# A change to a kernel

A Trainium2 kernel in Tile. Each change is traced through the code before it is run; then its result is given, and at the end why.

## The inputs

From the reference program:

~~~python
D_MODEL = 1024
BATCH = 1
SEQ = 2048
DEPTH = 1
D_MIX = D_MODEL
HEAD_DIM = 64
RWKV_WIDTH = D_MIX // 2
SB_WIDTH = D_MIX - RWKV_WIDTH
RWKV_HEADS = RWKV_WIDTH // HEAD_DIM
SB_HEADS = SB_WIDTH // HEAD_DIM
DECAY_LORA = 64
ICLR_LORA = 64
SHIFT_COLS = 3 * RWKV_WIDTH + DECAY_LORA + ICLR_LORA
RWKV_COLS = SHIFT_COLS + RWKV_WIDTH
SB_COLS = 4 * SB_WIDTH
IN_COLS = RWKV_COLS + SB_COLS
Q_BLOCK = 128
NORM_EPS = 1e-6
GN_EPS = 64e-5
kernel_name = "hymba_rwkv7_stickbreaking_adaln"
_drawn_inputs = setup_inputs
def setup_inputs(seed: int = 0) -> dict:
    key = jax.random.key(seed)
    ks = jax.random.split(key, 20)
    nrm = lambda k, shape, s: s * jax.random.normal(k, shape, jnp.float32)
    return {
        "x": nrm(ks[0], (BATCH, SEQ, D_MODEL), 1.0),
        "c": nrm(ks[1], (BATCH, D_MODEL), 1.0),
        "norm_g": 1.0 + nrm(ks[2], (DEPTH, D_MODEL), 0.05),
        "ada_w": nrm(ks[3], (DEPTH, D_MODEL, 3 * D_MODEL), 0.5 * D_MODEL ** -0.5),
        "ada_b": nrm(ks[4], (DEPTH, 3 * D_MODEL), 0.02),
        "w_in": nrm(ks[5], (DEPTH, D_MODEL, IN_COLS), D_MODEL ** -0.5),
        "w_out": nrm(ks[6], (DEPTH, D_MIX, D_MODEL), D_MIX ** -0.5),
        "tshift_mu": jax.random.uniform(ks[7], (DEPTH, SHIFT_COLS), jnp.float32),
        "decay_w0": jax.random.uniform(ks[8], (DEPTH, RWKV_WIDTH), jnp.float32, minval=-4.0, maxval=1.0),
        "decay_w2": nrm(ks[9], (DEPTH, DECAY_LORA, RWKV_WIDTH), 0.5 * DECAY_LORA ** -0.5),
        "iclr_a0": nrm(ks[10], (DEPTH, RWKV_WIDTH), 0.5),
        "iclr_a2": nrm(ks[11], (DEPTH, ICLR_LORA, RWKV_WIDTH), 0.5 * ICLR_LORA ** -0.5),
        "k_k": 0.85 + nrm(ks[12], (DEPTH, RWKV_WIDTH), 0.05),
        "k_a": 1.0 + nrm(ks[13], (DEPTH, RWKV_WIDTH), 0.05),
        "r_k": nrm(ks[14], (DEPTH, RWKV_HEADS, HEAD_DIM), 0.1),
        "rwkv_ln_w": 1.0 + nrm(ks[15], (DEPTH, RWKV_WIDTH), 0.05),
        "rwkv_ln_b": nrm(ks[16], (DEPTH, RWKV_WIDTH), 0.02),
        "sb_norm_g": 1.0 + nrm(ks[17], (DEPTH, SB_WIDTH), 0.05),
        "final_g": 1.0 + nrm(ks[18], (D_MODEL,), 0.05),
    }
def setup_inputs(seed=0):
    import zlib
    import numpy as np
    out = dict(_drawn_inputs(seed))
    spreads = {}
    factors = {'norm_g': 2.99,
     'ada_b': 3.179,
     'decay_w2': 5.08,
     'k_k': 64.0,
     'k_a': 5.847,
     'rwkv_ln_w': 33.825,
     'rwkv_ln_b': 64.0,
     'sb_norm_g': 34.506}
    for name, (base, spread) in spreads.items():
        noise = np.random.default_rng([zlib.crc32(name.encode()), seed]).standard_normal(out[name].shape)
        drawn = base * np.exp(spread * noise) if base else spread * noise
        out[name] = __import__('jax').numpy.asarray(drawn.astype(out[name].dtype))
    for name, factor in factors.items():
        out[name] = (out[name] * factor).astype(out[name].dtype)
    return out
~~~

## The kernel

This version passes the check below. Parts that the changes do not touch are left out, as marked.

~~~python
import math
from contextlib import ExitStack, nullcontext
import concourse.bass as bass
from concourse import mybir
from concourse.masks import make_identity
F32 = mybir.dt.float32
F32R = mybir.dt.float32r
F16 = mybir.dt.float16
BF16 = mybir.dt.bfloat16
I32 = mybir.dt.int32
AF = mybir.ActivationFunctionType
ALU = mybir.AluOpType
# ... lines 13 to 15 left out
P = 128
D = 1024
# ... lines 18 to 20 left out
def _bc(ap, shape):
    return ap.to_broadcast(shape)
def _side(*jobs):
    jobs = [[g, 0.0, float(t)] for g, t in jobs]
# ... lines 25 to 33 left out
def _prio(tc, gen, off):
    while True:
        with tc.high_priority(off):
            try:
                c = next(gen)
            except StopIteration:
                return
        yield c
def _merge(*jobs):
    _run(_side(*jobs))
def _run(gen):
    for _ in gen:
        pass
class _Slots:
    def __init__(self, nc, base, words, used, bufs):
        self.nc, self.base, self.words, self.used, self.bufs = nc, base, words, used, bufs
        self.rings, self.made = {}, {}
    def tile(self, shape, dtype, name, tag=None, bufs=None):
        tag = tag or name
        n = self.bufs if bufs is None else bufs
        ring = self.rings.setdefault(tag, [[], 0])
        size = math.prod(shape[1:]) * (2 if dtype in (F16, BF16) else 4)
        if len(ring[0]) < n:
            ring[0].append(self.used[0])
            self.used[0] += -(-size // 32) * 32
            assert self.used[0] <= 4 * self.words
        o = ring[0][ring[1] % n]
        ring[1] += 1
        key = (o, str(dtype), tuple(shape))
        if key not in self.made:
            self.made[key] = self.nc.alloc_sbuf_tensor_at(f"kept_{name}{o}", shape, dtype, offset=self.base + o)
        t = self.made[key]
        return t[tuple(slice(None) for _ in shape)]
def trunk(nc, a, out):
    import concourse.tile as tile
    ctx = ExitStack()
    PE, V, A, G, DMA = nc.tensor, nc.vector, nc.scalar, nc.gpsimd, nc.sync
    S = a["x"].shape[1]
    NB = S // TB
# ... lines 73 to 79 stand in the diff
    def dram(name, shape):
        return nc.dram_tensor(name, shape, F32, kind="Internal").ap()
    stage = ExitStack()
    tc = stage.enter_context(tile.TileContext(nc, schedule_with_timeline_sim=True, name="attention"))
    sm = stage.enter_context(tc.tile_pool(name="small", bufs=2))
    pp = stage.enter_context(tc.tile_pool(name="ps", bufs=2, space=PSUM))
    NM = [2, 3, 2]
    def mm_ps(name="mm"):
        return pp.tile([P, TB], F32, tag="mm", bufs=NM[0], name=name)
    def z_ps(name="z"):
        return pp.tile([P, TB], F32, tag="z", bufs=NM[1], name=name)
    def tr_ps(name="tr"):
        return pp.tile([P, TB], F32, tag="tr", bufs=NM[2], name=name)
    def av_ps(name="av"):
        return pp.tile([P, TB], F32, tag="av", bufs=1, name=name)
    ident = cp.tile([P, P], F32, name="ident")
    make_identity(nc, ident)
    ones = cp.tile([P, P], F32, name="ones")
    G.memset(ones, 1.0)
    mhalf = cp.tile([P, 8], F32, name="mhalf")
    G.memset(mhalf, -0.5)
    id2 = cp.tile([P, 64], F32, name="id2")
    V.tensor_copy(out=id2[0:64], in_=ident[0:64, 0:64])
    V.tensor_copy(out=id2[64:128], in_=ident[64:128, 64:128])
    crow = cp.tile([8, P], F32, name="crow")
    DMA.dma_start(out=crow, in_=a["c"][0].rearrange("(r c) -> r c", c=P))
# ... lines 106 to 114 left out
    A.activation(out=cact, in_=cps[:, 0:8], func=AF.Sigmoid)
    V.tensor_tensor(out=cact, in0=cact, in1=cps[:, 0:8], op=ALU.mult)
# ... lines 117 to 121 left out
        A.dma_start(out=rows[r0:r0 + n], in_=src[0, off:off + n * P].rearrange("(r c) -> r c", c=P))
# ... lines 123 to 127 left out
    V.tensor_copy(out=pv, in_=pv_ps[:, 0:nrow])
# ... lines 129 to 131 left out
    V.tensor_scalar(out=w0h, in0=vec("w0", 4), scalar1=0.5, scalar2=None, op0=ALU.mult)
    a0h = cp.tile([P, 4], F32, name="a0h")
    V.tensor_scalar(out=a0h, in0=vec("a0", 4), scalar1=0.5, scalar2=None, op0=ALU.mult)
    kah = cp.tile([P, 4], F32, name="kah")
    V.tensor_scalar(out=kah, in0=vec("ka", 4), scalar1=0.5, scalar2=None, op0=ALU.mult)
    kam = cp.tile([P, 4], F32, name="kam")
    V.tensor_scalar(out=kam, in0=vec("ka", 4), scalar1=-0.5, scalar2=1.0, op0=ALU.mult, op1=ALU.add)
    nkk = cp.tile([P, 4], F32, name="nkk")
    V.tensor_scalar(out=nkk, in0=vec("kk", 4), scalar1=-1.0, scalar2=None, op0=ALU.mult)
    mu1 = cp.tile([P, 13], F32, name="mu1")
    V.tensor_scalar(out=mu1, in0=vec("mu", 13), scalar1=-1.0, scalar2=1.0, op0=ALU.mult, op1=ALU.add)
# ... lines 143 to 152 left out
    kp = sbk.enter_context(tc.tile_pool(name="kv", bufs=1))
    xctx = ExitStack()
    xp_ = xctx.enter_context(tc.tile_pool(name="xp", bufs=10))
# ... lines 156 to 158 left out
        DMA.dma_start(out=ad, in_=ada_w[k * P:(k + 1) * P, e * D:(e + 1) * D])
# ... lines 160 to 174 left out
    V.tensor_tensor(out=shift, in0=mod[:, 0:8], in1=vec("bsh", 8), op=ALU.add)
    gk = cp.tile([P, 8], F32, name="gk")
    V.tensor_tensor(out=gk, in0=mod[:, 8:16], in1=vec("bsc", 8), op=ALU.add)
    V.scalar_tensor_tensor(out=gk, in0=gk, scalar=1.0, in1=vec("ng", 8), op0=ALU.add, op1=ALU.mult)
    bnd = cp.tile([P, 8], F32, name="bnd")
    ash = cp.tile([P, 8], F32, name="ash")
    V.scalar_tensor_tensor(out=bnd, in0=gk, scalar=-1.0, in1=gk, op0=ALU.mult, op1=ALU.max)
    V.scalar_tensor_tensor(out=ash, in0=shift, scalar=-1.0, in1=shift, op0=ALU.mult, op1=ALU.max)
    V.scalar_tensor_tensor(out=bnd, in0=bnd, scalar=32.0, in1=ash, op0=ALU.mult, op1=ALU.add)
    V.tensor_scalar(out=bnd, in0=bnd, scalar1=1e-30, scalar2=None, op0=ALU.max)
    hsc = cp.tile([P, 8], F32, name="hsc")
    V.tensor_scalar(out=hsc.bitcast(I32), in0=bnd.bitcast(I32), scalar1=0x7F800000, scalar2=None,
                    op0=ALU.bitwise_and)
    his = cp.tile([P, 8], F32, name="his")
    V.tensor_scalar(out=his, in0=hsc, scalar1=2.0 ** -14, scalar2=None, op0=ALU.mult)
    V.reciprocal(out=hsc, in_=his)
    gs = cp.tile([P, 8], F32, name="gs")
    V.tensor_tensor(out=gs, in0=gk, in1=hsc, op=ALU.mult)
    shs = cp.tile([P, 8], F32, name="shs")
    V.tensor_tensor(out=shs, in0=shift, in1=hsc, op=ALU.mult)
# ... lines 195 to 199 left out
    V.tensor_copy(out=hm2, in_=hm[:, :, 0])
    xmask = cp.tile([P, 1, 2, 64], F32, name="xmask")
# ... lines 202 to 204 left out
    G.iota(pidx, pattern=[[0, 64]], base=0, channel_multiplier=1)
    G.iota(cidx, pattern=[[1, 64]], base=0, channel_multiplier=0)
    V.tensor_scalar(out=pidx, in0=pidx, scalar1=63, scalar2=None, op0=ALU.bitwise_and)
    V.tensor_tensor(out=xmask[:, 0, 0], in0=pidx, in1=cidx, op=ALU.is_lt)
    V.tensor_tensor(out=xmask[:, 0, 1], in0=pidx, in1=cidx, op=ALU.is_le)
    V.tensor_scalar(out=pidx, in0=pidx, scalar1=4, scalar2=None, op0=ALU.logical_shift_right)
    V.tensor_scalar(out=cidx, in0=cidx, scalar1=4, scalar2=None, op0=ALU.logical_shift_right)
    V.tensor_tensor(out=fmask[:, 0], in0=pidx, in1=cidx, op=ALU.not_equal)
    def make_h(b):
# ... lines 214 to 229 left out
        for k in range(KB):
            tp = tr_ps()
# ... lines 232 to 250 left out
        DMA.dma_start(out=raw, in_=w_in[:, c0:c0 + P].rearrange("(k p) c -> p k c", p=P))
        wm = sm.tile([P, KB], F32, name="wm")
        V.tensor_reduce(out=wm, in_=raw, axis=AX.X, op=ALU.max, apply_absolute_value=True)
        V.tensor_tensor(out=wm, in0=wm, in1=his, op=ALU.mult)
        m1 = sm.tile([P, 1], F32, name="m1")
        V.tensor_reduce(out=m1, in_=wm, axis=AX.X, op=ALU.max)
        W[kind, j] = (raw, m1)
    def w_split(kind, j):
        raw, m1 = W[kind, j]
        tp = mm_ps("wtp")
# ... lines 261 to 263 left out
        V.tensor_reduce(out=m0[0:1], in_=tp[0:1, 0:P], axis=AX.X, op=ALU.max)
# ... lines 265 to 268 left out
        V.tensor_scalar(out=mx, in0=tq[:, 0:1], scalar1=1e-30, scalar2=None, op0=ALU.max)
        p2 = sm.tile([P, 1], F32, name="p2")
        V.tensor_scalar(out=p2.bitcast(I32), in0=mx.bitcast(I32), scalar1=0x7F800000, scalar2=None,
                        op0=ALU.bitwise_and)
        uns = wp.tile([P, 1], F32, tag="uns", bufs=8, name="uns")
        V.tensor_scalar(out=uns, in0=p2, scalar1=2.0 ** -14, scalar2=None, op0=ALU.mult)
        ws = sm.tile([P, 1], F32, name="ws")
        V.reciprocal(out=ws, in_=uns)
        rk = sm.tile([P, KB, 1], F32, name="rkw")
        V.tensor_scalar(out=rk[:, :, 0], in0=his, scalar1=ws, scalar2=None, op0=ALU.mult)
# ... lines 279 to 281 left out
        A.activation(out=wh, in_=raw, func=AF.Copy)
        V.tensor_tensor(out=wl, in0=raw, in1=wh, op=ALU.subtract)
# ... lines 284 to 297 left out
        ps = mm_ps(name)
# ... lines 299 to 307 left out
        ps = mm_ps(name)
# ... lines 309 to 321 left out
        ps = yield from inproj(w, b, "pss")
        t2 = pool.tile([P, TB + 1], F32, tag=tag, bufs=bufs, name="t2")
        um, u1 = w[3], w[4]
        A.activation(out=t2[:, 1:TB + 1], in_=ps, func=AF.Copy, scale=um)
        V.tensor_copy(out=t2[:, 0:1], in_=carry)
        nxt = sm.tile([P, 1], F32, tag=f"carry{mrow}", bufs=2, name="nxt")
        V.tensor_copy(out=nxt, in_=t2[:, TB:TB + 1])
        V.scalar_tensor_tensor(out=dst, in0=ps, scalar=u1, in1=t2[:, 0:TB], op0=ALU.mult, op1=ALU.add)
# ... lines 330 to 339 left out
        ps = yield from inproj(wq, b, "psq")
        A.activation(out=qt[:, 0, 0], in_=ps, func=AF.Copy, scale=wq[2])
        V.scalar_tensor_tensor(out=qt[:, 0, 1], in0=ps, scalar=wq[2], in1=qt[:, 0, 0].bitcast(F32),
                               op0=ALU.mult, op1=ALU.subtract)
        DMA.dma_start(out=qt[64:128, 1].bitcast(F32), in_=qt[64:128, 0].bitcast(F32))
        DMA.dma_start(out=qt[0:64, 1].bitcast(F32), in_=qt[64:128, 0].bitcast(F32))
        DMA.dma_start(out=qt[64:128, 0].bitcast(F32), in_=qt[0:64, 0].bitcast(F32))
        qst[n] = qt
    def proj_k(n):
        j, b = divmod(n, NB)
        wk = W["k", j]
        kt = kp.tile([P, 2, TB], F32R, tag="kt", bufs=NB + 1, name="kt")
        ps = yield from inproj(wk, b, "psk")
        lo = kp.tile([P, TB], F32R, tag="klo", bufs=1, name="klo")
        A.activation(out=kt[:, 0], in_=ps, func=AF.Copy, scale=wk[2])
        V.scalar_tensor_tensor(out=lo, in0=ps, scalar=wk[2], in1=kt[:, 0].bitcast(F32),
                               op0=ALU.mult, op1=ALU.subtract)
        DMA.dma_start(out=kt[64:128, 1].bitcast(F32), in_=kt[64:128, 0].bitcast(F32))
        DMA.dma_start(out=kt[0:64, 1].bitcast(F32), in_=lo[64:128].bitcast(F32))
        DMA.dma_start(out=kt[64:128, 0].bitcast(F32), in_=lo[0:64].bitcast(F32))
        kst[n] = kt
    def proj_v(n):
        j, b = divmod(n, NB)
        wv = W["v", j]
        vt = kp.tile([P, 4, 2, 2, 64], F32R, tag="vt", bufs=NB + 1, name="vt")
        ps = (yield from inproj_tok(wv, b, "psv")).rearrange("p (t h d) -> p t h d", t=4, h=2)
# ... lines 366 to 377 left out
    def combine(j, b, pool):
# ... lines 379 to 388 left out
        tp = tr_ps()
# ... lines 390 to 405 left out
    def scores(n, i, sb):
        j, b = divmod(n, NB)
        groups, att, carry, _ = step(n)
# ... lines 409 to 411 left out
        kt = kst[NB * j + kb]
# ... lines 413 to 436 left out
    def turn(n, i, sb):
        b = n % NB
        groups, att, _, _ = step(n)
        gi, ks = divmod(i, 4)
        q0 = ks if groups[gi][1] == b else 0
        tp = tr_ps()
# ... lines 443 to 450 left out
    def weigh(sb, n, i, ah, al, r):
        j, b = divmod(n, NB)
        groups, _, _, avs = step(n)
        gi, ks = divmod(i, 4)
        h, kb = groups[gi]
        first, last = kb == b and ks == 0, kb == 0 and ks == 3
# ... lines 457 to 464 left out
        if last:
# ... lines 466 to 468 left out
            lo = sb.tile([P, TB], F32, tag="ot", bufs=1, name="olo")
# ... lines 470 to 473 left out
    def finish(n, o2, sb):
        j, b = divmod(n, NB)
        tp = tr_ps("otp")
# ... lines 477 to 509 left out
    def gate_row():
        macc.append(xp_.tile([P, D], F32, tag="macc", bufs=2, name="macc"))
# ... lines 512 to 544 left out
    def fill(n, sb):
# ... lines 546 to 576 left out
        if n == NST - 1:
            for i in range(4):
# ... lines 579 to 581 left out
                if i < 3:
                    yield from w_split(("rk", "rr", "rv")[i], 0)
                if i < 2:
                    w_load(("rr", "rv")[i], 0)
        for g in gates:
            yield from g
        if b == 1:
            w_load("r", j)
    def fill_work(n):
        b = n % NB
# ... lines 592 to 595 left out
    with tc.tile_pool(name="sb", bufs=2) as sb:
        for n in range(NST):
            b = n % NB
            _merge((attend(n, sb), 8.6 + 10.48 * b), (fill(n, sb), fill_work(n)))
            if n == 1:
                zeros = sb.tile([P, TB], F32, tag="ot", bufs=1, name="zeros")
                G.memset(zeros, 0.0)
                for i in range(2):
                    dts.append(dram(f"dt{i}", [2, 2, 8, 65, 64]))
                    for m in range(2):
                        for h in range(2):
                            DMA.dma_start(out=dts[i][m, h].rearrange("c s t -> s c t")[0:64],
                                          in_=zeros[0:64].rearrange("p (c d) -> p c d", c=8))
# ... lines 609 to 616 stand in the diff
    sm = stage.enter_context(tc.tile_pool(name="small", bufs=2))
    dp = stage.enter_context(tc.tile_pool(name="dram", bufs=1, space=DRAM))
    pp = stage.enter_context(tc.tile_pool(name="ps", bufs=2, space=PSUM))
    NM[:] = [3, 2, 2]
    rwk = stage.enter_context(ExitStack())
    rc = rwk.enter_context(tc.tile_pool(name="rwc", bufs=1, reuse_waits="tile"))
    rst = rc.tile([P, TB], F32, name="rst")
    G.memset(rst, 1.0)
    G.memset(rst.rearrange("p (c t) -> p c t", t=64)[:, :, 0:1], 0.0)
    w2d = [a["decay_w2"][0], a["iclr_a2"][0]]
    w2 = rc.tile([P, P], F32, name="w2")
    for m in range(2):
        DMA.dma_start(out=w2[HS[m]], in_=w2d[m][:, 0:P])
    w2h = rc.tile([P, 2, TB], F32R, name="w2h")
    w2l = rc.tile([P, TB], F32R, name="w2l")
    lzs = [dp.tile([2, P, TB], F32, name=f"lzs{b}") for b in range(NB)]
    def split_w2():
        for m in range(2):
            raw = rp_.tile([P, TB], F32, tag="kn", name="w2r")
            for h in range(2):
                DMA.dma_start(out=raw[HS[h]], in_=w2d[m])
            G.tensor_copy(out=w2h[:, m], in_=raw)
            G.tensor_tensor(out=w2l[HS[m]], in0=raw[HS[m]], in1=w2h[HS[m], m].bitcast(F32), op=ALU.subtract)
    def split_lz(b, lz):
        hi = rp_.tile([P, TB], F32, tag="kn", name="lzh").bitcast(F32R)
        lo = rp_.tile([P, TB], F32, tag="tmp", name="lzl").bitcast(F32R)
# ... lines 643 to 647 left out
    rw = rwk.enter_context(tc.tile_pool(name="rw", bufs=1, reuse_waits="tile"))
    rpk = ExitStack()
    rp_ = rpk.enter_context(tc.tile_pool(name="rp", bufs=1, reuse_waits="tile"))
    ep = rp_.tile([P, 8, 65], F32, name="ep")
# ... lines 652 to 659 left out
    def invert():
# ... lines 661 to 665 left out
        def addup(out, a):
            V.tensor_reduce(out=out, in_=a, axis=AX.X, op=ALU.add)
        V.tensor_copy(out=view(pr, o + 1, [34, 8]), in_=view(pb, 1, [34, 8]))
        mult(view(pt, 0, [2, 4], [1, 2]), view(pr, o + 1, [68, 4], [0, 2]), view(pb, 18, [68, 4], [1, 2]))
        V.tensor_tensor(out=view(pr, o + 2, [68, 4], [1, 2]), in0=view(pb, 2, [68, 4], [1, 2]),
                        in1=view(pt, 0, [2, 4], [1, 2]), op=ALU.add)
        V.tensor_copy(out=view(pr, o + 18, [68, 4], [1, 2]), in_=view(pb, 18, [68, 4], [1, 2]))
        mult(view(pt, 0, [2, 4], [1, 2]), view(pr, o + 35, [68, 4], [0, 2]), view(pr, o + 2, [68, 4], [16, 2]))
        V.tensor_tensor(out=view(pr, o + 3, [68, 4], [16, 2]), in0=view(pr, o + 3, [68, 4], [16, 2]),
                        in1=view(pt, 0, [2, 4], [1, 2]), op=ALU.add)
        for k in (4, 8):
# ... lines 677 to 683 left out
            for q in range(nb):
                c = 34 * k * q
                mult(view(pt, q * k * kk, *dk), view(yb, q * kk, [k, k], [0, k], [1, k]),
                     view(pr, o + c + 17 * k, [0, k], [1, k], [16, k]))
# ... lines 688 to 698 stand in the diff
    def rw_start(j):
        bork = rp_.tile([P, P], F32, tag="bork", bufs=2, name="bork")
        V.tensor_scalar(out=bork, in0=hm.rearrange("p h d -> p (h d)"), scalar1=vec("rk", 1, j),
                        scalar2=None, op0=ALU.mult)
        car[j] = [zero1, zero1, zero1, bork]
    def stage_p(n):
        j, b = divmod(n, NB)
        B = blk[n] = {}
        X = V if n == 0 else G
        js = slice(j * P, (j + 1) * P)
        wk, wr, wv = (W[k, j] for k in ("rk", "rr", "rv"))
        cr = car[j]
        if j == 0:
            lz = rp_.tile([P, TB], F32, tag="th", name="lz")
            A.dma_start(out=lz, in_=lzd[b])
        else:
            lz = [rp_.tile([P, TB], F32R, tag=t, name="lz" + t) for t in ("lw", "th")]
            for m in range(2):
                DMA.dma_start(out=lz[m].bitcast(F32), in_=lzs[b][m])
# ... lines 718 to 724 stand in the diff
            cr[i] = yield from shifted(rp_, w, b, name, cr[i], dst)
        if j == 0:
            A.activation(out=lz[0:64], in_=lz[0:64], func=AF.Tanh)
            split_lz(b, lz)
# ... lines 729 to 731 left out
        def lora(m, name):
            ps = mm_ps(name)
            if j == 0:
                ins = PE.matmul(ps, w2[HS[m]], lz[HS[m]], start=True, stop=True)
            else:
                PE.matmul(ps, w2h[:, m, js], lz[m], start=True, stop=False)
                ins = PE.matmul(ps, w2l[HS[m], js], lz[m][HS[m]], start=False, stop=True)
            return ps, ins.ins
        def rates():
            pw, _ = lora(0, "pw")
            yield 0.85 if j == 0 else 0.43
            lw = rate["lw"] = rp_.tile([P, TB], F32, tag="lw", name="lw")
            A.activation(out=lw, in_=pw, func=AF.Tanh, scale=0.5, bias=w0h[:, j:j + 1])
# ... lines 745 to 747 left out
            th = rate["th"] = rp_.tile([P, TB], F32, tag="th", name="th")
            A.activation(out=th, in_=pa, func=AF.Tanh, scale=0.5, bias=a0h[:, j:j + 1])
            V.tensor_scalar(out=lw, in0=lw, scalar1=0.5 * NEG_E, scalar2=0.5 * NEG_E, op0=ALU.mult, op1=ALU.add)
            V.tensor_tensor_scan(out=lw, data0=rst, data1=lw, initial=0.0, op0=ALU.mult, op1=ALU.add)
            A.activation(out=ep[:, :, 1:65], in_=cv8(lw), func=AF.Exp)
            A.activation(out=lw, in_=lw, func=AF.Exp, scale=-1.0)
            V.tensor_copy(out=dc, in_=ep[:, :, 64:65])
        def keys():
            lw, th = rate["lw"], rate["th"]
            kn = rp_.tile([P, TB], F32, tag="kn", name="kn")
            A.activation(out=kn, in_=kt, func=AF.Copy, scale=nkk[:, j:j + 1])
            sq = rp_.tile([P, TB], F32, tag="tmp", name="sq")
            A.activation(out=sq, in_=kn, func=AF.Square)
            ks = rp_.tile([P, TB + 1], F32, tag="t2", bufs=2, name="ks")[:, 0:TB]
            V.tensor_scalar(out=ks, in0=th, scalar1=kah[:, j:j + 1], scalar2=kam[:, j:j + 1],
                            op0=ALU.mult, op1=ALU.add)
            yield 0.7
            pn = mm_ps("pn")
            for i in range(4):
                PE.matmul(pn[:, 2 * i:2 * i + 2], sq[:, i * P:(i + 1) * P], hm2, start=True, stop=True)
            nt = rp_.tile([P, 8, 1], F32, name="nt")
            V.tensor_scalar(out=nt[:, :, 0], in0=pn[:, 0:8], scalar1=1e-24, scalar2=-2.0, op0=ALU.max, op1=ALU.mult)
# ... lines 770 to 791 stand in the diff
        PE.matmul(pbo, cr[3], rt, start=True, stop=True)
        yield 0.85
        xv = rw.tile([P, TB], F32, tag="xv", name="xv")
        V.tensor_tensor(out=xv, in0=pbo, in1=vt, op=ALU.mult)
        B["xv"] = dp.tile([P, TB], F32, tag="xvd", bufs=4, name="xvd")
        DMA.dma_start(out=B["xv"], in_=xv)
# ... lines 798 to 827 stand in the diff
        for m in range(2):
# ... lines 829 to 937 stand in the diff
        ysb = B["ysb"]
        xv = rw.tile([P, TB], F32, tag="xv", name="xvr")
        DMA.dma_start(out=xv, in_=B["xv"])
        gv = rw.tile([P, TB], F32, tag="gv", name="gv")
        DMA.dma_start(out=gv, in_=ydram[j][b])
        st6 = sm.tile([P, 8, 6], F32, name="st6")
        mv = sm.tile([P, 8, 2], F32, name="mv")
        for q in range(8):
            V.bn_stats(out=st6[:, q], in_=ysb[:, q // 2, q % 2])
            V.bn_aggr(out=mv[:, q], in_=st6[:, q])
        vr = sm.tile([P, 8, 1], F32, name="vr")
        V.tensor_scalar(out=vr, in0=mv[:, :, 1:2], scalar1=64e-5, scalar2=None, op0=ALU.add)
        G.tensor_tensor(out=vr[:, :, 0], in0=vr[:, :, 0], in1=mhalf, op=ALU.pow)
        y8 = ysb.rearrange("p c h d -> p (c h) d")
        G.tensor_tensor(out=y8, in0=y8, in1=_bc(mv[:, :, 0:1], [P, 8, 64]), op=ALU.subtract)
        G.tensor_tensor(out=y8, in0=y8, in1=_bc(vr, [P, 8, 64]), op=ALU.mult)
        yield 1.5
        tp = z_ps("ytp")
        for i in range(4):
            PE.transpose(tp[:, i * P:(i + 1) * P], ysb[:, i].rearrange("p h d -> p (h d)"), ident)
        yield 0.44
        V.scalar_tensor_tensor(out=xv, in0=tp, scalar=vec("lnw", 1, j), in1=xv, op0=ALU.mult, op1=ALU.add)
        V.scalar_tensor_tensor(out=xv, in0=xv, scalar=vec("lnb", 1, j), in1=gv, op0=ALU.add, op1=ALU.mult)
        DMA.dma_start(out=ydram[j][b], in_=xv)
    def stage_pw(n):
        j, b = divmod(n, NB)
        if b == 0:
            rw_start(j)
        yield from stage_p(n)
        if j < 3:
            if b > 0:
                yield from w_split(("rk", "rr", "rv")[b - 1], j + 1)
            if b < 3:
                w_load(("rk", "rr", "rv")[b], j + 1)
    def stage_gtl(n):
        gn = stage_g(n - 1) if n > 0 else iter(())
        yield 1.0
        yield next(gn, 0)
        if n + 1 < NST:
            yield from stage_t(n + 1)
# ... lines 978 to 988 stand in the diff
        wl = hp.tile([P, 2, D], F32R, tag="htl", name="wol")
        for e in range(2):
            k = 2 * k2 + e
            raw = wp.tile([P, D], F32, tag="raw", bufs=1, name="wor")
            DMA.dma_start(out=raw, in_=w_out[k * P:(k + 1) * P])
            yield 0.5
            A.activation(out=wh[:, e], in_=raw, func=AF.Copy)
            V.tensor_tensor(out=wl[:, e], in0=raw, in1=wh[:, e].bitcast(F32), op=ALU.subtract)
            yield 0.5
        woh.append(wh)
        wol.append(wl)
    ys = {}
    def load_y(b, e):
        yt = []
        for m2 in range(4):
# ... lines 1004 to 1007 left out
            for m in range(2):
                DMA.dma_start(out=t[:, m], in_=ydram[2 * m2 + m][b][:, 2 * e * P:2 * (e + 1) * P])
            yt.append(t)
        ys[b, e] = yt
    def split_y(b, i):
        hi, lo = [], []
# ... lines 1014 to 1025 left out
    def out_proj(b):
# ... lines 1027 to 1030 left out
        for i in range(4):
            yh, yl = nxt
            ro = slice(b * TB + i * P, b * TB + (i + 1) * P)
            xt = op.tile([P, D], F32, tag="xr", bufs=2, name="xr")
            DMA.dma_start(out=xt, in_=x2[ro])
            for n in range(2):
                ns = slice(n * TB, (n + 1) * TB)
                ps = mm_ps("po")
# ... lines 1039 to 1049 left out
                G.tensor_tensor(out=xt[:, ns], in0=xt[:, ns], in1=yg, op=ALU.add)
            junk = wp.tile([P, D], F32, tag="raw", bufs=1, name="junk")
            ss = sm.tile([P, 1], F32, name="ssf")
            A.activation(out=junk, in_=xt, func=AF.Square, accum_out=ss)
            V.tensor_scalar(out=ss, in0=ss, scalar1=1.0 / D, scalar2=1e-6, op0=ALU.mult, op1=ALU.add)
            rs = sm.tile([P, 1], F32, name="rsf")
            G.tensor_tensor(out=rs, in0=ss, in1=mhalf[:, 0:1], op=ALU.pow)
# ... lines 1057 to 1063 stand in the diff
            _run(load_wout(3))
        if 0 <= n - (NST - 5) < 3:
            jobs.append((load_wout(n - (NST - 5)), 2))
        if n >= NST - 2:
            jobs.append((out_proj(n - NST + 2), 42))
        _merge(*jobs)
        if n + 3 == NST:
# ... lines 1071 to 1074 left out
            A.dma_start(out=gate, in_=gdram.rearrange("(o k) c -> o (k c)", o=1).to_broadcast([P, D]))
            fg = op.tile([P, D], F32, name="fg")
            A.dma_start(out=fg, in_=a["final_g"].rearrange("(o d) -> o d", o=1).to_broadcast([P, D]))
    _merge((stage_g(NST - 1), 2), (out_proj(NB - 2), 42))
    _run(out_proj(NB - 1))
# ... lines 1080 to 1083 left out
def kernel(**inputs):
    import numpy as np
    import concourse.bacc as bacc
    from concourse.bass_utils import run_bass_kernel_spmd
# ... lines 1088 to 1097 left out
~~~

## The check

Each version is built for the chip and then run in the instruction-level simulator with its race detector on. The run must end, and the outputs must be finite and agree with the reference within bounds. A version can fail by a data race, a semaphore race, a deadlock, NaN or inf, wrong values, a read of memory that it has not written, or a refusal by the build. The simulator fills memory that was never written with NaN and refuses most reads of bytes that still belong to an earlier tile. Tile gives a tile its slot at its first write; tiles of one tag take their slots in the order in which the code first writes them, while other ready work may be reordered; a deadlock over slots is found when the kernel is built.

## Change 1, to the kernel above

~~~diff
--- before.py
+++ after.py
@@ -73,7 +73,7 @@
     x2, out2 = a["x"][0], out[0]
     w_in, ada_w, w_out = a["w_in"][0], a["ada_w"][0], a["w_out"][0]
     base = -(-nc.sbuf_base // 32) * 32
-    words = 24100
+    words = 23848
     ctx.enter_context(nc.sbuf_tensor("kept", [P, words], F32))
     used = [0]
     cp, hp, wp = (_Slots(nc, base, words, used, n) for n in (1, max(NB, 4), 5))
@@ -609,8 +609,6 @@
     sbk.close()
     pace[0] = None
     HS = [slice(0, 64), slice(64, 128)]
-    KS = [slice(64, 128), slice(0, 64)]
-    SB, SK = [0, 1], [1, 0]
     stage.close()
     stage = ExitStack()
     tc = stage.enter_context(tile.TileContext(nc, name="rwkv"))
@@ -688,11 +686,10 @@
             for q in range(nb):
                 addup(view(pr, o + 34 * k * q + k, [16, k], [1, k]), view(pt, q * k * kk, *dk))
         V.tensor_copy(out=view(pr, 0, [16, 16], [1, 16]), in_=view(pr, o, [1, 16], [16, 16]))
-    sbd = []
-    for i in range(3):
-        e = rw.tile([P, P], F32, name=f"sbd{i}")
-        G.memset(e, 0.0)
-        sbd.append(e)
+    mtt = rw.tile([P, 8, P], F32, name="mtt")
+    G.memset(mtt, 0.0)
+    s0 = rc.tile([P, 64], F32, name="s0")
+    G.memset(s0, 0.0)
     def cv8(ap):
         return ap.rearrange("p (c t) -> p c t", t=64)
     blk, car = {}, {}
@@ -718,7 +715,7 @@
         rt = rp_.tile([P, TB], F32, tag="rt", name="rt")
         kt = rp_.tile([P, TB], F32, tag="kt", name="kt")
         vt = B["vt"] = rw.tile([P, TB], F32, tag="vt", bufs=2, name="vt")
-        ar = B["ar"] = rw.tile([P, 8, 2, 64], F32, tag="ar", bufs=3, name="ar")
+        ar = B["ar"] = rw.tile([P, 2, 8, 64], F32, tag="ar", bufs=2, name="ar")
         bk = B["bk"] = rw.tile([P, 8, 2, 64], F32, tag="bk", name="bk")
         dc = B["dc"] = sm.tile([P, 8, 1], F32, tag="dc", bufs=4, name="dc")
         def shift_in(i, w, name, dst):
@@ -770,22 +767,22 @@
             V.reciprocal(out=nt, in_=nt)
             nr = rp_.tile([P, TB], F32, tag="tmp", name="nr")
             A.activation(out=cv8(nr), in_=_bc(nt, [P, 8, 64]), func=AF.Copy)
-            X.tensor_tensor(out=ar[:, :, 0, :], in0=cv8(kn), in1=ep[:, :, 0:64], op=ALU.mult)
+            X.tensor_tensor(out=ar[:, 0], in0=cv8(kn), in1=ep[:, :, 0:64], op=ALU.mult)
             V.tensor_tensor(out=kt, in0=kt, in1=ks, op=ALU.mult)
             V.scalar_tensor_tensor(out=th, in0=th, scalar=1.0, in1=lw, op0=ALU.add, op1=ALU.mult)
-            for h in range(2):
-                X.tensor_tensor(out=bk[HS[h], :, SK[h], :], in0=cv8(kt)[HS[h]], in1=cv8(lw)[HS[h]], op=ALU.mult)
+            for e in range(2):
+                X.tensor_tensor(out=bk[:, e::2, 1 - e, :], in0=cv8(kt)[:, e::2], in1=cv8(lw)[:, e::2], op=ALU.mult)
             yield 0.7
             n2 = mm_ps("n2")
             for i in range(4):
                 PE.transpose(n2[:, i * P:(i + 1) * P], nr[:, i * P:(i + 1) * P], ident)
             V.tensor_tensor(out=th, in0=th, in1=n2, op=ALU.mult)
-            for h in range(2):
-                X.tensor_tensor(out=bk[HS[h], :, SB[h], :], in0=cv8(th)[HS[h]], in1=cv8(kn)[HS[h]], op=ALU.mult)
+            for e in range(2):
+                X.tensor_tensor(out=bk[:, e::2, e, :], in0=cv8(th)[:, e::2], in1=cv8(kn)[:, e::2], op=ALU.mult)
             yield 0.7
         yield from _side((shift_in(1, wk, "k", kt), 5.2), (rates(), 1.7 if j == 0 else 0.86))
         yield from _side((shift_in(0, wr, "r", rt), 5.2), (keys(), 2.1))
-        X.tensor_tensor(out=ar[:, :, 1, :], in0=cv8(rt), in1=ep[:, :, 1:65], op=ALU.mult)
+        X.tensor_tensor(out=ar[:, 1], in0=cv8(rt), in1=ep[:, :, 1:65], op=ALU.mult)
         X.tensor_tensor(out=rt, in0=rt, in1=kt, op=ALU.mult)
         yield from _side((shift_in(2, wv, "v", vt), 5.2), (stage_x(n), 3.48))
         pbo = mm_ps("pbo")
@@ -798,30 +795,28 @@
     def stage_x(n):
         B = blk[n]
         ar, bk, dt = B["ar"], B["bk"], dts[n % 2]
-        mn, ml = [], []
+        mt = B["mt"] = rw.tile([P, 2, 4, 2, 2, 64], F32, tag="mt", bufs=2, name="mt")
+        mn = B["mn"] = []
         for g in range(2):
-            mn.append(rw.tile([P, 4, 2, 64], F32, tag="mn", bufs=4, name="mn"))
-            ml.append(rw.tile([P, 4, 2, 64], F32, tag="ml", bufs=5, name="ml"))
+            mn.append(rw.tile([P, 2, 2, 2, 64], F32, tag="mn", bufs=4, name="mn"))
+            x1 = [z_ps("x1").rearrange("p (e i m t) -> p e i m t", e=2, i=2, m=2) for _ in range(2)]
+            for i in range(2):
+                for e in range(2):
+                    ch = 4 * g + 2 * i + e
+                    for q in range(4):
+                        h, m = q % 2, (q + q // 2) % 2
+                        PE.matmul(x1[h][HS[m], e, i], bk[HS[h], ch, m], ar[HS[h], :, ch, :], start=True, stop=True)
+                yield 0.44
             for h in range(2):
-                x1 = z_ps("x1").rearrange("p (c m t) -> p c m t", c=4, m=2)
-                for cc in range(4):
-                    ch = 4 * g + cc
-                    PE.matmul(x1[:, cc].rearrange("p m t -> p (m t)"), bk[HS[h], ch].rearrange("p m t -> p (m t)"),
-                              ar[HS[h], ch].rearrange("p m t -> p (m t)"), start=True, stop=True)
-                for m, t in ((0, mn[g]), (1, ml[g])):
-                    V.tensor_tensor(out=t[:, :, h, :], in0=x1[:, :, m, :],
-                                    in1=_bc(xmask[:, :, m, :], [P, 4, 64]), op=ALU.mult)
-                yield 0.87
-        def MN(ch):
-            return mn[ch // 4][:, ch % 4]
-        def ML(ch):
-            return ml[ch // 4][:, ch % 4]
-        B["MN"], B["ML"] = MN, ML
+                for m, t in ((0, mn[g][:, :, :, h, :]), (1, mt[:, :, 2 * g:2 * g + 2, h, 1, :])):
+                    V.tensor_tensor(out=t, in0=x1[h][:, :, :, m, :],
+                                    in1=_bc(xmask[:, :, m:m + 1, :], [P, 2, 2, 64]), op=ALU.mult)
+            yield 0.1
         dn = dp.tile([2, 8, 65, 64], F32, tag="dn", bufs=2, name="dn")
         for g in range(2):
-            for h in range(2):
-                DMA.dma_start(out=dn[h, 4 * g:4 * g + 4].rearrange("c s t -> s c t")[0:64],
-                              in_=mn[g][HS[h], :, h, :])
+            for e in range(2):
+                DMA.dma_start(out=dn[e, 4 * g:4 * g + 4].rearrange("c s t -> s c t")[0:64],
+                              in_=mn[g][HS[e], e].rearrange("p i h t -> p (i h) t"))
         DMA.dma_start(out=view(pb, 0, [16, 16], [1, 16]),
                       in_=bass.AP(tensor=dn.tensor, offset=dn.offset, ap=[[1040, 64], [64, 16], [1, 16]]))
         invert()
@@ -829,109 +824,145 @@
             DMA.dma_start(out=bass.AP(tensor=dt.tensor, offset=dt.offset + m * 66560,
                                       ap=[[1040, 64], [64, 16], [1, 16]]), in_=view(pr, 256 * m, [16, 16], [1, 16]))
         t16 = B["t16"] = rw.tile([P, 2, 8, 64], F32, tag="t16", name="t16")
-        for h in range(2):
+        for e in range(2):
             for m in range(2):
-                DMA.dma_start(out=t16[HS[h], m], in_=dt[m, h].rearrange("c s t -> s c t")[0:64])
+                DMA.dma_start(out=t16[HS[e], m], in_=dt[m, e].rearrange("c s t -> s c t")[0:64])
+    IH = [(i, h) for i in range(4) for h in range(2)]
     def stage_t(n):
         B = blk[n]
-        bk, vt, MN = B["bk"], B["vt"], B["MN"]
-        tm = B["tm"] = rw.tile([P, 8, 2, 64], F32, tag="tm", bufs=2, name="tm")
+        bk, vt, ar, mn, mt = B["bk"], B["vt"], B["ar"], B["mn"], B["mt"]
         for g in range(2):
-            tp = z_ps("tmp")
-            for cc in range(4):
-                PE.transpose(tp[:, cc * P:(cc + 1) * P], bk[:, 4 * g + cc].rearrange("p m t -> p (m t)"), ident)
+            tp = z_ps("tmp").rearrange("p (e c d) -> p e c d", e=2, c=4)
+            for e in range(2):
+                for i in range(2):
+                    PE.transpose(tp[:, e, 2 * i:2 * i + 2].rearrange("p h d -> p (h d)"),
+                                 bk[:, 4 * g + 2 * i + e].rearrange("p m t -> p (m t)"), ident)
             yield 0.44
-            A.activation(out=tm[:, 4 * g:4 * g + 4].rearrange("p c h d -> p (c h d)"), in_=tp, func=AF.Copy)
-        zg = B["zg"] = rw.tile([P, 8, 2, 64], F32, tag="zg", bufs=2, name="zg")
-        vp = z_ps("vp").rearrange("p (c h d) -> p c h d", c=4, h=2)
+            A.activation(out=mt[:, :, 2 * g:2 * g + 2, :, 0, :].rearrange("p e i h d -> p e (i h) d"), in_=tp,
+                         func=AF.Copy)
+        zg = B["zg"] = rw.tile([P, 2, 4, 2, 64], F32, tag="zg", name="zg")
+        vp = z_ps("vp")
         for i in range(4):
-            PE.transpose(vp[:, i].rearrange("p h d -> p (h d)"), vt[:, i * P:(i + 1) * P], ident)
+            PE.transpose(vp[:, i * P:(i + 1) * P], vt[:, i * P:(i + 1) * P], ident)
         yield 0.44
         for e in range(2):
-            for h in range(2):
-                A.activation(out=zg[KS[h], e::2, h, :], in_=vp[HS[e], :, h, :], func=AF.Copy)
+            A.activation(out=zg[HS[1 - e], e].rearrange("p i h d -> p (i h d)"), in_=vp[HS[e]], func=AF.Copy)
+        ab = B["ab"] = rw.tile([P, 4, 2, 2, 64], F32, tag="ab", name="ab")
+        ap = z_ps("ap")
+        for i in range(4):
+            PE.transpose(ap[:, i * P:(i + 1) * P], ar[:, 0, 2 * i:2 * i + 2].rearrange("p c t -> p (c t)"), ident)
+        yield 0.44
+        A.activation(out=ab[:, :, :, 0, :].rearrange("p i h d -> p (i h) d"),
+                     in_=ap.rearrange("p (c d) -> p c d", c=8), func=AF.Copy)
         bvp = z_ps("bvp").rearrange("p (c d) -> p c d", c=8)
-        for ch in range(8):
-            for h in range(2):
-                PE.matmul(bvp[HS[h], ch], MN(ch)[KS[h], h, :], zg[KS[h], ch, h, :], start=True, stop=True)
-            if ch % 4 == 3:
-                yield 0.76
-        bvs = B["bvs"] = rw.tile([P, 8, 64], F32, tag="bvs", bufs=2, name="bvs")
-        A.activation(out=bvs, in_=bvp, func=AF.Copy)
+        for i, h in IH:
+            for e in range(2):
+                PE.matmul(bvp[HS[e], 2 * i + h], mn[i // 2][HS[1 - e], e, i % 2, h], zg[HS[1 - e], e, i, h],
+                          start=True, stop=True)
+            if (i % 2, h) == (1, 1):
+                yield 0.5
+        A.activation(out=ab[:, :, :, 1, :].rearrange("p i h d -> p (i h) d"), in_=bvp, func=AF.Copy)
     def stage_l(n):
         B = blk[n]
-        MN, t16 = B["MN"], B["t16"]
-        rf = B["rf"] = rw.tile([P, 8, 64], F32, tag="rf", bufs=2, name="rf")
+        mn, t16 = B["mn"], B["t16"]
+        rf = B["rf"] = rw.tile([P, 8, 64], F32, tag="rf", name="rf")
         fp = z_ps("fp").rearrange("p (c d) -> p c d", c=8)
-        for ch in range(8):
-            for h in range(2):
-                PE.matmul(fp[HS[h], ch], MN(ch)[HS[h], h, :], t16[HS[h], 0, ch], start=True, stop=True)
-            if ch % 4 == 3:
-                yield 0.76
+        for i, h in IH:
+            for e in range(2):
+                PE.matmul(fp[HS[e], 2 * i + h], mn[i // 2][HS[e], e, i % 2, h], t16[HS[e], 0, 2 * i + h],
+                          start=True, stop=True)
+            if (i % 2, h) == (1, 1):
+                yield 0.5
         ft = rw.tile([P, 8, 64], F32, tag="ft", name="ft")
         V.tensor_tensor(out=ft, in0=fp, in1=_bc(fmask, [P, 8, 64]), op=ALU.mult)
         xp = z_ps("xp").rearrange("p (c d) -> p c d", c=8)
-        for ch in range(8):
-            for h in range(2):
-                PE.matmul(xp[HS[h], ch], ft[HS[h], ch], t16[HS[h], 1, ch], start=True, stop=True)
-            if ch % 4 == 3:
-                yield 0.76
+        for c in range(8):
+            for e in range(2):
+                PE.matmul(xp[HS[e], c], ft[HS[e], c], t16[HS[e], 1, c], start=True, stop=True)
+            if c % 4 == 3:
+                yield 0.5
         V.tensor_tensor(out=rf, in0=xp, in1=t16[:, 1], op=ALU.add)
         lo, hi = [slice(0, 32), slice(64, 96)], slice(32, 64)
-        for i in range(2):
+        for _ in range(2):
             xp = z_ps("xp").rearrange("p (c d) -> p c d", c=8)
-            for ch in range(8):
+            for c in range(8):
+                for e in range(2):
+                    PE.matmul(xp[lo[e], c, hi], ft[HS[e], c, 0:32], rf[HS[e], c, hi], start=True, stop=True)
+                if c % 4 == 3:
+                    yield 0.4
+            for e in range(2):
+                V.tensor_tensor(out=rf[lo[e], :, hi], in0=xp[lo[e], :, hi], in1=t16[lo[e], 1, :, hi], op=ALU.add)
+    def stage_z(n):
+        B = blk[n]
+        ar, rf, ab, zg, mt, dc = (B[k] for k in ("ar", "rf", "ab", "zg", "mt", "dc"))
+        at = rw.tile([P, 4, 2, 64], F32, tag="at", name="at")
+        for g in range(2):
+            zp = z_ps("zp").rearrange("p (c m d) -> p c m d", c=4, m=2)
+            for i, h in IH[4 * g:4 * g + 4]:
+                for e in range(2):
+                    PE.matmul(zp[HS[e], 2 * (i % 2) + h].rearrange("p m d -> p (m d)"), rf[HS[e], 2 * i + h],
+                              ab[HS[e], i, h].rearrange("p m d -> p (m d)"), start=True, stop=True)
+            yield 0.9
+            A.activation(out=at[:, 2 * g:2 * g + 2].rearrange("p i h d -> p (i h) d"), in_=zp[:, :, 0, :], func=AF.Copy)
+            for e in range(2):
+                A.activation(out=zg[HS[e], e, 2 * g:2 * g + 2].rearrange("p i h d -> p (i h) d"),
+                             in_=zp[HS[e], :, 1, :], func=AF.Copy)
+        rq = B["rq"] = rw.tile([P, 8, 64], F32, tag="rq", name="rq")
+        mr = [tr_ps("mr").rearrange("p (i m d) -> p i m d", i=4, m=2) for _ in range(2)]
+        for i in range(4):
+            for q in range(4):
+                e, h = q % 2, (q + q // 2) % 2
+                PE.matmul(mr[e][HS[h], i].rearrange("p m d -> p (m d)"), at[HS[e], i, h],
+                          mt[HS[e], e, i, h].rearrange("p m d -> p (m d)"), start=True, stop=True)
+            if i % 2 == 1:
+                yield 0.5
+        for e in range(2):
+            for h in range(2):
+                V.tensor_tensor(out=mtt[HS[h], e::2, 64 * h:64 * h + 64], in0=mr[e][HS[h], :, 0, :],
+                                in1=_bc(id2[HS[h]].rearrange("p (o d) -> p o d", o=1), [64, 4, 64]), op=ALU.add)
+            V.tensor_tensor(out=rq[:, e::2], in0=mr[e][:, :, 1, :], in1=ar[:, 1, e::2], op=ALU.add)
+        np_ = z_ps("np").rearrange("p (c d) -> p c d", c=8)
+        for i in range(4):
+            for e in range(2):
                 for h in range(2):
-                    PE.matmul(xp[lo[h], ch, hi], ft[HS[h], ch, 0:32], rf[HS[h], ch, hi], start=True, stop=True)
-                if ch % 4 == 3:
-                    yield 0.55
-            for h in range(2):
-                V.tensor_tensor(out=rf[lo[h], :, hi], in0=xp[lo[h], :, hi], in1=t16[lo[h], 1, :, hi], op=ALU.add)
-    state = [0]
+                    PE.matmul(np_[HS[h], 2 * i + e], mt[:, e, i, h, 0], zg[:, e, i, h], start=True, stop=True)
+            if i % 2 == 1:
+                yield 0.45
+        n0 = B["n0"] = rw.tile([P, 8, 64], F32, tag="n0", name="n0")
+        V.tensor_tensor(out=n0, in0=np_, in1=_bc(dc, [P, 8, 64]), op=ALU.mult)
+        yp = z_ps("y0").rearrange("p (i h d) -> p i h d", i=4, h=2)
+        for i, h in IH:
+            for e in range(2):
+                PE.matmul(yp[HS[e], i, h], mt[:, e, i, h, 1], zg[:, e, i, h], start=True, stop=True)
+            if (i % 2, h) == (1, 1):
+                yield 0.45
+        y0 = B["y0"] = rw.tile([P, 4, 2, 64], F32, tag="y0", name="y0")
+        A.activation(out=y0, in_=yp, func=AF.Copy)
+    state = [None]
     def stage_c(n):
-        j, b = divmod(n, NB)
+        b = n % NB
         B = blk[n]
-        ML, rf, ar, bvs, zg, dc, tm = (B[k] for k in ("ML", "rf", "ar", "bvs", "zg", "dc", "tm"))
-        if b == 0:
-            for h in range(2):
-                G.memset(sbd[state[0] % 3][HS[h], h * 64:h * 64 + 64], 0.0)
+        rq, n0, y0, dc = (B[k] for k in ("rq", "n0", "y0", "dc"))
+        sall = rw.tile([P, 8, 64], F32, tag="sall", bufs=2, name="sall")
+        before = [s0 if b == 0 else state[0]] + [sall[:, ch] for ch in range(7)]
+        sp = av_ps("sp").rearrange("p (c d) -> p c d", c=8)
+        for ch in range(8):
+            if b == NB - 1 and ch == 7:
+                break
+            PE.matmul(sp[:, ch], mtt[:, ch], before[ch], start=True, stop=True)
+            V.scalar_tensor_tensor(out=sall[:, ch], in0=sp[:, ch], scalar=dc[:, ch], in1=n0[:, ch],
+                                   op0=ALU.mult, op1=ALU.add)
+            yield 1
+        state[0] = sall[:, 7]
+        yr = [tr_ps("yr").rearrange("p (i d) -> p i d", i=8) for _ in range(2)]
+        for i in range(4):
+            for q in range(4):
+                e, h = q % 2, (q + q // 2) % 2
+                PE.matmul(yr[h][HS[e], i], rq[HS[h], 2 * i + e], before[2 * i + e][HS[h]], start=True, stop=True)
+        yield 1
         ysb = B["ysb"] = rw.tile([P, 4, 2, 64], F32, tag="ysb", name="ysb")
-        for g in range(2):
-            rp = tr_ps("rp").rearrange("p (c h d) -> p c h d", c=4, h=2)
-            sp = av_ps("sp").rearrange("p (c e d) -> p c e d", c=4, e=2)
-            for cc in range(4):
-                ch = 4 * g + cc
-                st, sn = sbd[state[0] % 3], sbd[(state[0] + 1) % 3]
-                PE.matmul(rp[:, cc].rearrange("p h d -> p (h d)"), ar[:, ch].rearrange("p m t -> p (m t)"), st,
-                          start=True, stop=False, skip_group_check=True)
-                last = b == NB - 1 and ch == 7
-                yield 1
-                if not last:
-                    sd = rw.tile([P, P], F32, tag="sd", bufs=2, name="sd")
-                    A.activation(out=sd, in_=st, func=AF.Copy, scale=dc[:, ch])
-                ws = rw.tile([P, 64], F32, tag="ws", bufs=2, name="ws")
-                for h in range(2):
-                    V.tensor_tensor(out=ws[HS[h]], in0=rp[0:64, cc, h], in1=bvs[HS[h], ch], op=ALU.add)
-                for h in range(2):
-                    PE.matmul(sp[HS[h], cc, 0], rf[HS[h], ch], ws[HS[h]], start=True, stop=True)
-                yield 1
-                for h in range(2):
-                    A.activation(out=zg[HS[h], ch, h, :], in_=sp[HS[h], cc, 0], func=AF.Copy)
-                if not last:
-                    for h in range(2):
-                        PE.matmul(sp[HS[h], cc, 1], tm[:, ch, h, :], zg[:, ch, h, :], start=True, stop=True)
-                    for h in range(2):
-                        V.scalar_tensor_tensor(out=sn[HS[h], h * 64:h * 64 + 64], in0=sp[HS[h], cc, 1],
-                                               scalar=dc[HS[h], ch], in1=sd[HS[h], h * 64:h * 64 + 64],
-                                               op0=ALU.mult, op1=ALU.add)
-                for h in range(2):
-                    PE.matmul(rp[64:128, cc, h], ML(ch)[:, h, :], zg[:, ch, h, :], start=False, stop=True,
-                              skip_group_check=True)
-                state[0] += 1
-                yield 1
-            for e in range(2):
-                (A.activation if e else V.tensor_copy)(out=ysb[HS[e], 2 * g:2 * g + 2], in_=rp[64:128, e::2],
-                                                       **({"func": AF.Copy} if e else {}))
+        for h in range(2):
+            V.tensor_tensor(out=ysb[:, :, h, :], in0=yr[h][:, 0:4], in1=y0[:, :, h, :], op=ALU.add)
     def stage_g(n):
         j, b = divmod(n, NB)
         B = blk.pop(n)
@@ -978,11 +1009,12 @@
         yield from gn
         if n + 1 < NST:
             yield from stage_l(n + 1)
+            yield from stage_z(n + 1)
     def combines():
         for b in range(NB):
             yield from combine(3, b, None)
     _merge((stage_pw(0), 22), (combines(), 6))
-    _merge((stage_gtl(-1), 9), (stage_pw(1), 22))
+    _merge((stage_gtl(-1), 13.5), (stage_pw(1), 22))
     woh, wol = [], []
     def load_wout(k2):
         wh = hp.tile([P, 2, D], F32R, tag="hth", name="woh")
@@ -1057,7 +1089,7 @@
             V.scalar_tensor_tensor(out=xt, in0=xt, scalar=rs, in1=fg, op0=ALU.mult, op1=ALU.mult)
             DMA.dma_start(out=out2[ro], in_=xt)
     for n in range(NST):
-        jobs = [(_prio(tc, stage_c(n), 100), 24), (stage_gtl(n), 17)]
+        jobs = [(_prio(tc, stage_c(n), 100), 13), (stage_gtl(n), 17.5)]
         if n + 2 < NST:
             jobs.append((stage_pw(n + 2), 22))
         if n == NST - 2:
~~~

### Trace

1. Hunks in order.
- `words` goes 24100 to 23848.
- `KS`, `SB`, `SK` are removed.
- `sbd` gives way to one persistent `mtt` [P,8,128] and `s0`.
- `ar` becomes [P,2,8,64], `bufs` 3 to 2. `bk` halves are chosen by chunk parity.
- `stage_x`: two `z` tiles per group, new `mt` (2 slots), `mn` reshaped, `ml` gone.
- `stage_t`: `tm`, `bvs` replaced by `mt`, `ab`; `zg` goes to one slot.
- `stage_l`: `rf` goes to one slot.
- New `stage_z`: `at`, `rq`, `n0`, `y0` (one slot each), two `tr` tiles `mr`, `z` tiles.
- `stage_c`: rewritten around `sall`, `av` tile `sp` and two `tr` tiles `yr`.
- `stage_gtl` appends `stage_z(n + 1)`; merge weights become 13.5, 13 and 17.5.

2. Space. Increases: `mtt` 4096, `mt` 16384, `ab` 4096, `at`, `rq`, `n0`, `y0` 8192 together, `sall` 4096, `s0` 256, total 37120 bytes. Decreases: `sbd` 1536, `ar` 4096, `ml` 10240, `tm` 8192, `zg` 4096, `bvs` 4096, `rf` 2048, `sd` 1024, `ws` 512, total 35840. Growth is 1280, against 1008 returned by `words`. The net is 272 bytes, and the whole total cannot be formed from printed lines.

3. Removed names. `KS` is replaced by `HS[1 - e]`, and no printed use of `SB`, `SK`, `ML`, `bvs`, `tm` or `sbd` remains. `s0` is cleared by `G.memset(s0, 0.0)`. The off-diagonal blocks of `mtt` are cleared once, and later writes touch only `mtt[HS[h], e::2, 64 * h:64 * h + 64]`. Every read is covered.

4. Layout of `bk`. For even chunks (e=0) slot 0 holds th·kn and slot 1 holds kt·lw; for odd chunks they swap. `x1[h][HS[m], e, i]` puts slot m on half m, so `mn[g][HS[e], e]` is always the th·kn part and `mn[..][HS[1 - e], e, ..]` the other. `zg[HS[1 - e], e]` receives V for parity e, and `vp[HS[e]]` holds the tokens of parity e. The halves agree.

5. Do row tiles collide in a bank? In `x1`, row half h writes only `x1[h]`; in `mr`, row half e writes only `mr[e]`; in `yr`, row half h writes only `yr[h]`. Each row tile has its own PSUM tile, and the Trainium skill's PSUM page says that different row tiles cannot access the same PSUM bank at the same time. In `bvp` the two row halves write different partition halves of one bank; that page measured the collision per bank × quadrant, and these quadrants differ.

6. Last chunk of a head pair: `if b == NB - 1 and ch == 7: break` leaves `sall[:, 7]` unwritten. Its only reader would be the next trip's `before[0]`, but at b=0 that is `s0`. `before[7]` is `sall[:, 6]`, written. No unwritten read.

7. `mtt` has a single copy. Does `stage_z(n + 1)` overwrite it in code before `stage_c(n)` has emitted its reads? The body of `_side` is left out in part; its records `[g, 0.0, float(t)]` indicate the job with the least done/total goes next, and the weights are meaningful only so.
`stage_c` yields 1 per chunk, so chunk 7 is emitted at 7/13 = 0.538.
`stage_gtl` costs: 1.0 first, 1.5 from `stage_g`, `stage_t` 0.44·4 + 0.5·2 = 2.76, the rest of `stage_g` 0.44, `stage_l` 1 + 1 + 1.6 = 3.6, `stage_z` 0.9·2 then 0.5·2 before the `mtt` writes. That is 12.1/17.5 = 0.69. For n=0 `gn` is `iter(())`, so 10.16/17.5 = 0.58. Both come after 0.538, so the values are the right ones.

8. Reuse of `ar` (2 slots): `ar(n)` is last read in `stage_z(n)`, during trip n-1, and `ar(n+2)` is written in trip n. `mt` and `mn` follow the same pattern. `bk` has one slot: `stage_t(n+1)` emits its transposes by about 3/17.5 = 0.17, while the `bk(n+2)` write comes at about 0.4 of 22, and `x1` later still. `z` order is therefore safe.

9. `rq` has one slot, from `tile_pool(name="rw", bufs=1, ...)`. `rq(n)` is last read by the `yr` matmuls of `stage_c(n)`; `rq(n+1)` is first written by `V.tensor_tensor(out=rq[:, e::2], in0=mr[e]...)`. Both stages are merged in trip n. `yr` and `mr` share tag `tr`, and `NM[:] = [3, 2, 2]` gives it two slots. Can `mr(n+1)` take both slots before `yr(n)`?
- `yr(n)` is emitted after eight yields: 8/13 = 0.615 (seven yields, 0.538, at b = NB-1).
- `mr(n+1)` is first written after the two 0.9 yields. For n ≥ 1 that is 1 + 1.5 + 2.76 + 0.44 + 3.6 + 1.8 = 11.1, and 11.1/17.5 = 0.634. `yr` is first by a little, and the cycle does not close.
- For n = 0 there is no `stage_g`: `yield next(gn, 0)` adds 0 and `yield from gn` nothing. The sum is 1 + 2.76 + 3.6 + 1.8 = 9.16, and 9.16/17.5 = 0.523. Here `mr(1)` is written in code before `yr(0)`.

10. Trip n = 0 followed through. `mr[0]` and `mr[1]` of step 1 are both first written at i=0 (q=0 and q=1) and occupy both `tr` slots. `mr[0]` is freed only after the `rq(1)` add for e=0. That add needs the single `rq` slot, held by `rq(0)` until `PE.matmul(yr[h][HS[e], i], rq[HS[h], ...` of `stage_c(0)` has run. Those matmuls need a `tr` slot, which stands behind `mr(1)`. The chain is rq(1) → rq(0) release → yr(0) → tr slot → mr(1) release → rq(1).

11. Does anything open it? `_prio(tc, stage_c(n), 100)` raises priority but does not change the code order of first writes within a tag. No third `tr` slot and no second `rq` slot is printed. `reuse_waits="tile"` does not let a slot go while readers remain. The previous code had one `tr` tile, `rp`, in `stage_c` and none in `stage_gtl`, so this cycle is new.

12. `n0` and `y0` also have one slot. Their writers hold `z` tiles and wait on `stage_c(n)`, whose `sp` uses `av` and whose `yr` uses `tr`. They add no cycle of their own.

13. Weighing: layouts, coverage and banks close. The one fault found is the slot cycle at n = 0, and it is met while the kernel is built, before any value exists. It rests on the merge order of the partly hidden `_side`, with a margin of 0.523 against 0.615. The forecast is a deadlock over slots.

Verdict before the run: it deadlocks (chance of passing: 24 in 100).

### Result

The version deadlocked.

~~~text
DeadlockException: Deadlock detected!
Tile bork_22574 (needed by I-22575, InstTensorScalarPtr from kernel.py::698) is waiting for a slot of tag 'bork' (without tag= or offset=, a tile's tag is its name) of pool 'rp' (bufs=2); all of that tag's slots are held by bork_18585, bork_20422.
Tile gv_20446 (needed by I-20447, InstDMACopy from kernel.py::973) is waiting for a slot of tag 'gv' (without tag= or offset=, a tile's tag is its name) of pool 'rw' (bufs=1); all of that tag's slots are held by gv_19902.
Tile yr_19675 (needed by I-19677, InstMatmult from kernel.py::961) is waiting for a slot of tag 'tr' of pool 'ps' (bufs=2); all of that tag's slots are held by mr_19618, mr_19619.
Tile rq_19617 (needed by I-19651, InstTensorTensor from kernel.py::923) is waiting for a slot of tag 'rq' (without tag= or offset=, a tile's tag is its name) of pool 'rw' (bufs=1); all of that tag's slots are held by rq_19165.
Tile y0_19739 (needed by I-19740, InstActivation from kernel.py::940) is waiting for a slot of tag 'y0' (without tag= or offset=, a tile's tag is its name) of pool 'rw' (bufs=1); all of that tag's slots are held by y0_19309.
Tile ar_19882 (needed by I-20091, InstTensorTensor from kernel.py::770) is waiting for a slot of tag 'ar' (without tag= or offset=, a tile's tag is its name) of pool 'rw' (bufs=2); all of that tag's slots are held by ar_18875, ar_19366.
If the tiles on a line above must be live at the same time, raise bufs= for their tag or give some of them another tag.
  line 1127, in kernel: trunk(nc, aps, o)
  line 1112, in trunk: stage.close()
~~~

## Trying a fix

Steps 9 and 10 found it: yr_19675 waits for tr slots held by mr_19618 and mr_19619, while rq_19617 waits for rq_19165. A repair must emit yr(0) before mr(1). Raising weight 13 does that without SBUF; a second rq slot costs 2048 bytes.

~~~diff
--- before.py
+++ after.py
@@ -1090,5 +1090,5 @@
             DMA.dma_start(out=out2[ro], in_=xt)
     for n in range(NST):
-        jobs = [(_prio(tc, stage_c(n), 100), 13), (stage_gtl(n), 17.5)]
+        jobs = [(_prio(tc, stage_c(n), 100), 18), (stage_gtl(n), 17.5)]
         if n + 2 < NST:
             jobs.append((stage_pw(n + 2), 22))
~~~

yr(0) is emitted at 8/18 = 0.444, before mr(1) at 9.16/17.5 = 0.523; the last reads of rq and y0 also precede their next writers. For n of at least 1, ysb(n) at 9/18 = 0.5 (8/18 = 0.444 at b = NB-1) still follows the transposes of stage_g(n-1), near 0.30. No space is added. The risks are the partly hidden merge order and a fault of layout or values that the deadlock hid. Chance of passing: 77 in 100.

The patched version passed the check.

The pass confirms that the slot ring is gone from the build and that outputs and race checks hold; the patched version was not run on a chip. It cures the fault by emission order alone, which rests on the partly left-out `_side`. "A repair must emit yr(0) before mr(1)" is too strong: a second `rq` slot would open the ring too, if its 2048 bytes fit.

## Why change 1 failed

The rule that decides is the stated one: tiles of one tag are first written in code order. Here a later step's tiles take every slot of a tag that the reader of an earlier step's single-slot buffer still needs, and they are freed only after the next write of that buffer, so the ring closes.

Before the change `stage_gtl` took no `tr` tile, so only `stage_c` competed for that tag inside the pair, and `rf`, `bvs` and `zg` crossed from one trip to the next with two slots each. The `y0` line of the message is a branch of the ring, and its `ar`, `gv` and `bork` lines are likely backlog.

On a chip. The build stops while the instructions are being ordered, so no program exists and nothing reaches a chip.

The trace in hindsight. The forecast was right. Steps 9 and 10 decided it.

Step 11 is false in "one `tr` tile, `rp`, in `stage_c`": `tr_ps("rp")` stood inside `for g in range(2)`, so there were two per trip, one after the other. There were indeed none in `stage_gtl`.

Steps 7 to 9 rested on the left-out body of `_side`. The deadlock bears out the order in trip n = 0, and the pass with weight 18 agrees with it. The order at n ≥ 1 under weight 13 (0.634 against 0.615) stays untested: the first build stopped, and the patched version has another weight.

In step 8, "`z` order is therefore safe" was not derived, but the patched version passed with those tiles as they were. The space total that step 2 left open fits as well.

To carry over. When a change gives two merged generators tiles of one tag, and a buffer whose slots can all be held passes between them, compute which generator writes the tag first on every trip, above all the first trip, where a stage is missing and the ratios shift.
